# A change to a kernel

A Trainium2 kernel in raw Bass. Each change is traced through the code before it is run; then its result is given, and at the end why.

## The inputs

From the reference program:

~~~python
D_MODEL = 2048
BATCH = 1
SEQ = 256
DEPTH = 2
DEC_BATCH = 8
DEC_SEQ = 8
PAST_LEN = 2048
PAGE_SIZE = 128
N_META = 16
N_EVEN = (DEPTH + 1) // 2
N_ODD = DEPTH // 2
D_A = D_MODEL // 2
H_A = 8
BS_A = D_A // H_A
CONV_A = 4
C_RG = 8.0
D_B = D_MODEL // 2
H_B = 8
DK_B = D_B // H_B
DV_B = D_B // H_B
CHUNK_B = 64
LB_FLOOR = 1e-30
D_C = D_MODEL // 2
GROUP_C = 16
G_C = D_C // GROUP_C
P_C = 64
D_FF = ((8 * D_MODEL // 3 + 127) // 128) * 128
CONV_F = 3
EPS = 1e-6
EVEN_SPLITS = (D_A, D_A, D_B, D_B, D_B, D_B)
EVEN_SPLIT_IDX = tuple(int(v) for v in np.cumsum(EVEN_SPLITS)[:-1])
kernel_name = "hybrid_rglru_hgrn2_s5_convffn_step"
F32 = jnp.float32
~~~

The reference program's inputs, by name, type and shape:

~~~text
x_prompt: float32 [1, 256, 2048]
x_sample: float32 [8, 8, 2048]
state_a_conv: float32 [1, 8, 3, 1024]
state_a_h: float32 [1, 8, 1024]
state_b_S: float32 [1, 8, 8, 128, 128]
state_c_re: float32 [1, 8, 64, 64]
state_c_im: float32 [1, 8, 64, 64]
state_ffn_conv: float32 [2, 8, 2, 5504]
meta_tokens: float32 [16, 2048]
g_mix: float32 [2, 2048]
w_in_e: float32 [1, 2048, 6144]
conv_a_w: float32 [1, 4, 1024]
conv_a_b: float32 [1, 1024]
w_ra: float32 [1, 8, 128, 128]
b_ra: float32 [1, 8, 128]
w_ia: float32 [1, 8, 128, 128]
b_ia: float32 [1, 8, 128]
lam_a: float32 [1, 1024]
lb_logits: float32 [1, 1024]
gn_b: float32 [1, 1024]
w_out_e: float32 [1, 2048, 2048]
w_in_c: float32 [1, 2048, 1024]
lam_re: float32 [1, 64, 64]
lam_im: float32 [1, 64, 64]
log_dt: float32 [1, 64]
bmat_re: float32 [1, 64, 64, 16]
bmat_im: float32 [1, 64, 64, 16]
cmat_re: float32 [1, 64, 16, 64]
cmat_im: float32 [1, 64, 16, 64]
d_skip: float32 [1, 1024]
w_glu_v: float32 [1, 1024, 2048]
w_glu_g: float32 [1, 1024, 2048]
g_ffn: float32 [2, 2048]
w_up: float32 [2, 2048, 5504]
w_gate: float32 [2, 2048, 5504]
conv_f_w: float32 [2, 3, 5504]
conv_f_b: float32 [2, 5504]
w_down: float32 [2, 5504, 2048]
g_final: float32 [2048]
~~~

## The kernel

This version passes the check below. Parts that the changes do not touch are left out, as marked.

~~~python
import numpy as np
import concourse.bass as bass
from concourse import mybir
from contextlib import ExitStack
F32 = mybir.dt.float32
F32R = mybir.dt.float32r
U32 = mybir.dt.uint32
ALU = mybir.AluOpType
ACT = mybir.ActivationFunctionType
ds = bass.ds
P = 128
D = 2048
DC = D // P
META, SEQ = 16, 256
TP = META + SEQ
NS, LS = 8, 8
T = TP + NS * LS
DA = D // 2
HEADS = DA // P
FFC = 43
DFF = FFC * P
EPS = 1e-6
C_RG = 8.0
RING = 4
# ... lines 25 to 57 left out
PCOLS = _n
class Steps:
    def __init__(self, eng, sem):
        self.eng, self.sem, self.base, self.k, self.i, self.per = eng, sem, 0, 0, None, 0
    def then(self, ins):
        ins.then_inc(self.sem, 1)
        self.k += 1
        if self.i is None:
            self.eng.wait_ge(self.sem, self.base + self.k)
        else:
            self.eng.wait_ge(self.sem, self.i * self.per + (self.base + self.k))
# ... lines 69 to 77 left out
    def enter(self, i, per, first=0):
# ... lines 79 to 84 left out
class Phase:
# ... lines 86 to 94 left out
    def bank(self, r):
        return r % self.banks
def plan():
    out, t, g = {}, 0, 0
    rows = [("head", HEADS, 12, 6, 3), ("wout", 8, 4, 2, 2)]
# ... lines 100 to 122 left out
def build(nc, a, o):
    PH, _ = plan()
    ctx = ExitStack()
    with ctx:
        def sb(name, shape, dt=F32):
            return ctx.enter_context(nc.sbuf_tensor(name, shape, dt))
        def sem(name):
            return ctx.enter_context(nc.semaphore(name))
        X = sb("X", [P, DC, T])
# ... lines 132 to 134 left out
        prm = sb("prm", [P, PCOLS])
        ident = sb("ident", [P, P])
        ones = sb("ones", [P, P])
        masks = sb("masks", [P, 4])
        rs = sb("rs", [P, T])
        ssq = sb("ssq", [P, T])
        sq = sb("sq", [P, T])
        hlast = sb("hlast", [P, 1 + NS, HEADS])
        ncva = sb("ncva", [P, 1 + NS, 3, HEADS])
        tiny = sb("tiny", [P, 12, HEADS])
        rate, lbm, oml = tiny[:, 0, :], tiny[:, 1, :], tiny[:, 2, :]
# ... lines 146 to 153 left out
        h, at_u = place("h", [P, DC, 2, T], at_h, F32R)
        def union(at, *items):
            out = []
            for name, shape in items:
                t, at = place(name, shape, at)
                out.append(t)
            return out
        xin, rows = union(at_u, ("xin", [P, 3, D]), ("rows", [P, 9, P]))
        (XA, CT, IG, AA, HH, GA, Q, FZ, V, GB, SB, K, FM, QF, W, OB, TK, TV, TVM, WR, SS, SR, FE, FT, AT, AX, EM, M8) = union(
            at_u, ("XA", [P, 363]), ("CT", [P, 363]), ("IG", [P, T]), ("AA", [P, T]), ("HH", [P, T]), ("GA", [P, T]),
            ("Q", [P, T]), ("FZ", [P, T]), ("V", [P, T]), ("GB", [P, T]), ("SB", [P, T]), ("K", [P, 3 * P]),
            ("FM", [P, T]), ("QF", [P, T]), ("W", [P, T]), ("OB", [P, T]), ("TK", [P, 3, P]), ("TV", [P, 3, P]),
# ... lines 166 to 171 stand in the diff
            at_u, ("UP", [P, UPW]), ("CV", [P, UPW]), ("GT", [P, T]), ("AC", [P, T]),
            ("SF", [P, NS * 2, FFC]), ("NCF", [P, 1 + NS, 2, FFC]), ("srow", [P, 6, P]), ("orow", [P, 7, P]))
        xs, _ = place("xs", [P, 2, PAIRS, T], 0)
        U5, CTm, BTm, A5, A16, ys5, TT, cm5, m1v, st5, mp5 = union(
# ... lines 176 to 180 left out
        tw5, = union(at_btm + 4 * (16 * P + 2 * 4 * PAIRS), ("tw5", [P, 2, PAIRS, CH // 2]))
        fin5, = union(at_m1v, ("fin5", [P, 1 + NS, 2, PAIRS]))
        SC, = union(at_m1v + 4 * 2 * DVE_PAIRS * PCH, ("SC", [P, PCH, 2, PAIRS]))
        ZV, = union(at_h, ("ZV", [P, ZV_RING, 4, TP - CH]))
        ZP, = union(at_btm, ("ZP", [P, ZP_RING, 4, TP - CH]))
        io5o, = union(at_btm, ("io5o", [2 * PAIRS, 9, P]))
        r5, CN, CX, Bn, BX, B2, io5, zz = union(
            0, ("r5", [PAIRS, 16, P]), ("CN", [P, 2, 8, P5]), ("CX", [P, 2, 8, P]), ("Bn", [P, 2, PAIRS, C5]),
            ("BX", [P, 2, 8, P]), ("B2", [P, 2, PAIRS, C5]), ("io5", [2 * PAIRS, NS, P]), ("zz", [P, 4, PAIRS]))
        GS, VT = union(at_u, ("GS", [P, T]), ("VT", [P, T]))
        yg, yo = union(at_u, ("yg", [P, 2, T]), ("yo", [P, 3, D]))
        wide = [ctx.enter_context(nc.psum_tensor(f"banks{2 * i}", [P, 2, 512], F32)) for i in range(2)]
        bank = [wide[i // 2][:, i % 2, :] for i in range(4)]
        bank += [ctx.enter_context(nc.psum_tensor(f"bank{i}", [P, 512], F32)) for i in range(4, 8)]
# ... lines 195 to 201 stand in the diff
        SP = wide[0][:, :, 0:DVE_PAIRS * CH].rearrange("p r (q c) -> p r q c", c=CH)
        landed = [sem(f"landed{s}") for s in range(RING)]
        rounded = sem("rounded")
        split = sem("split")
        used = sem("used")
        evac = sem("evac")
        h_hi, h_lo = sem("h_hi"), sem("h_lo")
        act_hi, act_lo = sem("act_hi"), sem("act_lo")
        ssq_added = sem("ssq_added")
        ms_done = sem("ms_done")
        ms_inv = sem("ms_inv")
        rstd = sem("rstd")
        dchain, pchain = sem("dchain"), sem("pchain")
# ... lines 215 to 221 stand in the diff
        sg, sk, gated = sem("sg"), sem("sk"), sem("gated")
        lv_ready, lv_done, lv_taken = sem("lv_ready"), sem("lv_done"), sem("lv_taken")
        ks_end, tvm, masks_made = sem("ks_end"), sem("tvm"), sem("masks_made")
        conv_in, ct, xc, gates, gates_read = sem("conv_in"), sem("ct"), sem("xc"), sem("gates"), sem("gates_read")
# ... lines 226 to 241 left out
        rowsets = [
            [(a["g_mix"].rearrange("l (c p) -> (l c) p", p=P), 32), (a["g_ffn"].rearrange("l (c p) -> (l c) p", p=P), 32),
# ... lines 244 to 252 left out
        def x_columns(eng, g):
            xp, xsm = a["x_prompt"][0], a["x_sample"].rearrange("s t d -> (s t) d")
            cols = slice(g * (D // 4), (g + 1) * (D // 4))
            for t, r0, r1, src in ((0, 0, META, a["meta_tokens"]), (0, META, P, xp[0:P - META]), (1, 0, P, xp[P - META:2 * P - META]),
                                   (2, 0, META, xp[2 * P - META:SEQ]), (2, META, META + NS * LS, xsm)):
                eng.dma_start(xin[r0:r1, t, cols], src[:, cols]).then_inc(x_in[g], 16)
        def one(t, c):
            return t[:, ds(c, 1), :].rearrange("p a t -> p (a t)")
        def part(t, c, r):
            return t[:, ds(c, 1), r, :].rearrange("p a t -> p (a t)")
        def col(name, k=0):
            return prm[:, COL[name] + k:COL[name] + k + 1]
# ... lines 265 to 317 left out
        def _(e):
            e.dma_start(ident[:], a["c_ident"]).then_inc(consts_in, 16)
            for g in (0, 2, 3):
                x_columns(e, g)
            def load(ph, i, j, w, k0, kn, c):
                e.wait_ge(split, ph.tile(i, j) + 1)
                e.dma_start(raw[:, j % RING, 0:kn * P].rearrange("p (k n) -> p k n", k=kn),
                            w[k0 * P:(k0 + kn) * P, ds(c, P)].rearrange("(k p) n -> p k n", p=P)) \
                    .then_inc(landed[j % RING], 16)
            ph = ph_head = PH["head"]
            columns = [3 * DA, 2 * DA, 4 * DA, 0, 5 * DA, DA]
            for j in range(12):
                load(ph, 0, j, a["w_in_e"][0], 8 * (j % 2), 8, columns[j // 2])
                if j == RING - 1:
                    e.dma_start(masks[:], a["c_masks"]).then_inc(rows_in, 16)
                    for q, sets in enumerate(rowsets):
                        r = 0
                        for src, n in sets if q else ():
                            e.dma_start(rows[r:r + n, q, :], src).then_inc(rows_in, 16)
# ... lines 337 to 358 left out
            with e.Fori(0, 8) as i:
                for j in range(4):
                    load(PH["glu"], i, j, a["w_glu_v" if j % 2 == 0 else "w_glu_g"][0], 0, 8, i * (2 * P) + (j // 2) * P)
            ffn(1)
        @block.scalar
        def _(e):
            sc = nc.scalar
            def round_tile(ph, i, j):
                e.wait_ge(landed[j % RING], (ph.slot_use(i, j) + 1) * 16)
                e.wait_ge(used, ph.tile(i, j) + 1 + RING)
                sc.activation(wh[:, j % RING, :], raw[:, j % RING, :], ACT.Copy).then_inc(rounded, 1)
            def hi_of_x(ph, i, r, g, c):
                e.wait_ge(evac, ph.group(i, r) + 1 + BANK_CREDIT)
                sc.activation(part(h, c, 0), one(X, c), ACT.Copy, scale=prm[:, ds(c + g, 1)]).then_inc(h_hi, 1)
            def norm_root(n):
                e.wait_ge(ms_inv, n + 1)
                sc.activation(rs[:], rs[:], ACT.Sqrt).then_inc(rstd, 1)
            r = 0
            for src, n in rowsets[0]:
                e.dma_start(rows[r:r + n, 0, :], src).then_inc(gains_in, 16)
                r += n
            x_columns(e, 1)
            def row_columns(q):
# ... lines 382 to 409 stand in the diff
                for j in range(12):
# ... lines 411 to 418 stand in the diff
                        sc.activation(K[:, 0:T], FZ[:], ACT.Sigmoid, scale=-1.0).then_inc(sk, 1)
                    if j == 7:
                        e.wait_ge(conv_in, n)
                        sc.activation(CT[:, 0:360], XA[:, 3:363], ACT.Identity, scale=dcol("conv_a_w", i, 24),
                                      bias=dcol("conv_a_b", i)).then_inc(ct, 1)
                    if j == 8:
                        e.wait_ge(vt, n)
                        sc.activation(TV[:, 0:2, :], BO[:, 0:256].rearrange("p (a n) -> p a n", a=2), ACT.Copy)
                        sc.activation(TV[0:80, 2, :], BO[0:80, 256:384], ACT.Copy).then_inc(tv_copied, 1)
# ... lines 428 to 430 left out
                    if j == 10:
                        e.wait_ge(gates, n)
                        sc.activation(RT[:], BM[0][:, 0:T], ACT.Sigmoid, bias=dcol("b_ra", i))
                        sc.activation(IG[:], BM[1][:, 0:T], ACT.Sigmoid, bias=dcol("b_ia", i)).then_inc(gates_read, 1)
                        e.wait_ge(gates_read, n)
                        sc.activation(AA[:], RT[:], ACT.Exp, scale=tiny[:, 0, ds(i, 1)]).then_inc(aa, 1)
                        sc.activation(CT[:, 0:T], RT[:], ACT.Tanh, scale=tiny[:, 0, ds(i, 1)]).then_inc(th, 1)
                    if j == 11:
                        e.wait_ge(t_in, n)
                        sc.activation(RT[:], RT[:], ACT.Sqrt, scale=-1.0).then_inc(mu, 1)
            def end_of(i, j):
                n = i + 1
                if j == 0:
                    e.wait_ge(kt, n)
                    sc.activation(TK[:, 0:2, :], BM[0][:, 0:256].rearrange("p (a n) -> p a n", a=2), ACT.Copy)
                    sc.activation(TK[0:80, 2, :], BM[0][0:80, 256:384], ACT.Copy).then_inc(tk_copied, 1)
                    e.wait_ge(evac, ph.group(i, 5) + 1 + BANK_CREDIT)
                    sc.activation(GA[:], GA[:], ACT.Gelu_apprx_tanh).then_inc(ga, 1)
                if j == 1:
                    e.wait_ge(inter, n + 1)
                    sc.activation(OB[:], BO[:, 0:T], ACT.Copy)
                    sc.activation(W[:], BO[:, 0:T], ACT.Square).then_inc(oo, 1)
                    e.wait_ge(u_ready, n)
                    e.wait_ge(s_out, i * 32 + 16)
                    sc.activation(SR[:], BA[0][:, 0:P], ACT.Copy).then_inc(sr_copied, 1)
                if j == 2:
                    e.wait_ge(oa, n)
                    sc.activation(part(act, i * 2, 0), HH[:], ACT.Copy).then_inc(act_hi, 1)
# ... lines 459 to 461 left out
                if j == 6:
                    e.wait_ge(ob, n)
                    sc.activation(part(act, i * 2 + 1, 0), OB[:], ACT.Copy).then_inc(act_hi, 1)
# ... lines 465 to 471 left out
            first = PH["wout"]
# ... lines 473 to 488 left out
            def past_copied(l, qs):
                for q in qs:
                    w = min(P, 688 - q * P)
                    e.wait_ge(sf_t, l * 6 + q + 1)
                    sc.activation(SF.rearrange("p a f -> p (a f)")[:, q * P:q * P + w], TB[q % 4][:, 0:w], ACT.Copy).then_inc(sf_c, 1)
            def last_copied(l, qs):
                for q in qs:
                    w = min(P, 774 - q * P)
                    e.wait_ge(nc_t, 3 + l * 7 + q + 1)
                    sc.activation(orow[0:w, q, :], TB[q % 4][0:w, 0:P], ACT.Copy).then_inc(nc_c, 1)
            with e.Fori(2, 4) as i:
                wout(i)
            for q in range(3):
                w = (P, 216 - P, 72)[q]
                e.wait_ge(nc_t, q + 1)
                sc.activation(orow[0:w, q, :], TB[q][0:w, 0:P], ACT.Copy).then_inc(nc_c, 1)
# ... lines 505 to 515 left out
            def ffn(l, gnext):
                for p, (f0, n) in enumerate(PARTS):
                    ph = PH[f"up{l}{p}"]
                    cc = l * FFC + f0
                    def up(i, first=False):
                        for j in range(4):
# ... lines 522 to 524 left out
                            if j == 1:
                                e.wait_ge(up_in, i + (cc + 1))
                                sc.activation(CV[:, 0:UPW - 2], UP[:, 2:UPW], ACT.Identity,
                                              scale=dcol("conv_f_w", i, (l * 3 + 2) * FFC + f0),
# ... lines 529 to 532 left out
                            if j == 3:
                                e.wait_ge(prod, i + (cc + 1))
                                sc.activation(part(act, i, 0), AC[:], ACT.Copy).then_inc(act_hi, 1)
# ... lines 536 to 576 left out
            sc.activation(r5[:, 11, :], r5[:, 9, :], ACT.Sin, scale=0.5).then_inc(a5a, 1)
# ... lines 578 to 580 left out
            for k in range(PAIRS):
                e.wait_ge(x5, 8 * (k // 4) + k % 4 + 1)
                sc.activation(xs[:, 0, k, :], bank[k % 4][:, 0:T], ACT.Copy).then_inc(x5a, 1)
            for k, c in enumerate(YORDER):
# ... lines 585 to 587 left out
                sc.activation(act[:, c, 0, :], ys5[:, k % 2], ACT.Copy).then_inc(act_hi, 1)
            for s in range(9):
                e.wait_ge(fs_t, s + 1)
                sc.activation(io5o[:, s, :], BM[s % 2][0:2 * PAIRS, 0:P], ACT.Copy).then_inc(fs_c, 1)
# ... lines 592 to 596 left out
            def glu(i):
                for j in range(4):
                    round_tile(ph, i, j)
                    if j % 2:
                        e.wait_ge(used, ph.tile(i, j) + 1 + CREDIT)
                        sc.activation(GS[:], bank[j][:, 0:T], ACT.Sigmoid).then_inc(gsig, 1)
# ... lines 603 to 611 left out
            norm_root(NORMS["final"])
            e.wait_ge(out_dma, 16 * (STORES_A + 2 * STORES_F + STORES_C))
            for c in range(DC):
                e.wait_ge(y_t, c + 1)
                sc.activation(yo[:, 0:2, c * P:(c + 1) * P], bank[c % 2][:, 0:256].rearrange("p (a n) -> p a n", a=2), ACT.Copy)
                sc.activation(yo[0:64, 2, c * P:(c + 1) * P], bank[c % 2][0:64, 256:384], ACT.Copy).then_inc(y_c, 1)
                if c % 4 == 3:
                    c0, c1 = (c - 3) * P, (c + 1) * P
                    e.wait_ge(y_c, c + 1)
                    e.dma_start(o["y_prompt"][0, 0:P, c0:c1], yo[:, 0, c0:c1]).then_inc(out_dma, 16)
                    e.dma_start(o["y_prompt"][0, P:2 * P, c0:c1], yo[:, 1, c0:c1]).then_inc(out_dma, 16)
                    e.dma_start(o["y_sample"].rearrange("s t d -> (s t) d")[:, c0:c1], yo[0:64, 2, c0:c1]).then_inc(out_dma, 16)
            e.wait_ge(out_dma, 16 * (STORES_A + 2 * STORES_F + STORES_C + 12))
            e.wait_ge(s_out, 32 * HEADS + 16)
        @block.gpsimd
# ... lines 627 to 643 stand in the diff
                n = i + 1
                e.dma_start(WR[:, 0, :], a["w_ra"][0, ds(i, 1)].rearrange("a k n -> k (a n)")).then_inc(wr_in, 16)
                e.dma_start(WR[:, 1, :], a["w_ia"][0, ds(i, 1)].rearrange("a k n -> k (a n)")).then_inc(wr_in, 16)
                st.enter(i, POOL_HEAD)
                e.wait_ge(gated, n)
                for h in (1, 2, 4, 8, 16, 32, 64):
                    f = decays(h)[:, 0:level_cols(h) // h]
                    st.then(gp.tensor_tensor(decays(2 * h), f[:, 0::2], f[:, 1::2], ALU.mult))
                e.wait_ge(evac, PH["head"].group(i, 1) + 1 + BANK_CREDIT)
                e.wait_ge(inter, i + 1)
                gp.tensor_tensor(QF[:], Q[:], FM[:], ALU.mult).then_inc(lv_ready, 1)
                for s in range(1, NLV - 1):
# ... lines 656 to 658 left out
                    if h < 128:
                        q, k = halves_of(QF[:, 0:cols], h, 1), halves_of(K[:, 0:cols], h, 0)
                        gp.tensor_tensor(q, q, by(0), ALU.mult).then_inc(lv_ready, 1)
                        gp.tensor_tensor(k, k, by(1), ALU.mult).then_inc(lv_ready, 1)
                    else:
                        gp.tensor_tensor(K[:, 0:P], K[:, 0:P], decays(h)[:, 1:2].to_broadcast([P, P]), ALU.mult).then_inc(lv_ready, 1)
                    if s == 5:
# ... lines 666 to 668 left out
                        ends = st.mark(gp.tensor_tensor(FE[:], f, ones[:, 0:NS], ALU.mult))
# ... lines 670 to 672 left out
                gp.tensor_tensor(K[:, 0:TP - CH], K[:, 0:TP - CH], decays(CH)[:, PCH - 1:PCH].to_broadcast([P, TP - CH]), ALU.mult)                     .then_inc(ks_end, 1)
                st.need(ends)
                e.wait_ge(tv_copied, n)
                gp.tensor_tensor(TVM[0:80], TV[0:80, 2:3, :].to_broadcast([80, NS, P]),
                                 M8[0:80].unsqueeze(2).to_broadcast([80, NS, P]), ALU.mult).then_inc(tvm, 1)
                e.wait_ge(gates_read, n)
                st.then(gp.tensor_tensor(IG[:], IG[:], XC[:], ALU.mult))
                e.wait_ge(mu, n)
                gp.tensor_tensor(IG[:, 1:T], IG[:, 1:T], RT[:, 1:T], ALU.mult).then_inc(b_ready, 1)
                st.leave(HEADS)
            def squares(ph, groups, norm):
                e.wait_ge(ms_done, norm)
                st.then(gp.memset(ssq[:], 0.0))
                with e.Fori(0, ph.bodies) as i:
# ... lines 687 to 694 stand in the diff
                for q in range(6):
                    w = min(P, 688 - q * P)
                    e.dma_start(srow[0:w, q, :], src[q * P:q * P + w]).then_inc(sf_in, 16)
            e.wait_ge(act_lo, 2 * HEADS)
            e.wait_ge(s_out, 32 * HEADS + 16)
            load_past(0)
            squares(PH["wout"], (0, 1), 1)
            squares(PH["down02"], (0, 1), 2)
            e.wait_ge(evac, PH["win"].group(0, 0) + BANK_CREDIT)
# ... lines 704 to 706 left out
            for r, n in enumerate(("bmat_re", "bmat_im")):
                e.dma_start(Bn[:, r], a[n][0].rearrange("(q g) p c -> (g p) q c", g=2)).then_inc(in5, 16)
            for r, n in enumerate(("cmat_re", "cmat_im")):
                e.dma_start(CN[:, r], a[n][0].rearrange("(j g) c p -> (g c) j p", g=8)).then_inc(in5, 16)
            for r, n in enumerate(("state_c_re", "state_c_im")):
# ... lines 712 to 714 left out
            gp.tensor_copy(re[:, :, 0], A5[:, 0, 0, :])
# ... lines 716 to 728 left out
            gp.tensor_copy(A16[:, 1, 1, :], im[:, :, CH - 1]).then_inc(a16, 1)
# ... lines 730 to 733 left out
            gp.memset(mp5[:, 0, 0, 0:1], 0.0).then_inc(scan5p, 1)
# ... lines 735 to 737 left out
            for q in range(POOL_PAIRS):
                if q >= ZP_RING:
                    e.wait_ge(z_used, place_of(q - ZP_RING))
                spread(gp, ZP[:, q % ZP_RING], q, SC[:, 0:PCH - 1, :, q].rearrange("p c r -> p r c")).then_inc(zp_made, 1)
# ... lines 742 to 747 left out
        def _(e):
            v = nc.vector
            st = Steps(e, dchain)
            def split_tile(ph, i, j):
                e.wait_ge(rounded, ph.tile(i, j) + 1 + RING)
                v.tensor_tensor(wl[:, j % RING, :], raw[:, j % RING, :], wh[:, j % RING, :].bitcast(F32), ALU.subtract) \
                    .then_inc(split, 1)
            def multiplied(ph, i, j):
                e.wait_ge(used, ph.tile(i, j) + 1 + CREDIT)
            def lo_of_x(c, g, hn):
                e.wait_ge(h_hi, hn)
                hi = part(h, c, 0).bitcast(F32)
                v.scalar_tensor_tensor(out=part(h, c, 1), in0=one(X, c), scalar=prm[:, ds(c + g, 1)], in1=hi,
                                       op0=ALU.mult, op1=ALU.subtract).then_inc(h_lo, 1)
            def norm_inverse(n):
                e.wait_ge(ms_done, n + 1)
                st.then(v.tensor_scalar(rs[:], BO[:, 0:T], 1.0 / D, EPS, ALU.mult, ALU.add))
                v.reciprocal(rs[:], rs[:]).then_inc(ms_inv, 1)
                e.wait_ge(rstd, n + 1)
            v.memset(tiny[:, 11, 0:1], 0.0).then_inc(split, CREDIT)
            v.memset(tiny[:, 11, 1:2], 0.0).then_inc(used, CREDIT)
            v.memset(tiny[:, 11, 2:3], 0.0).then_inc(evac, BANK_CREDIT)
            v.memset(tiny[:, 11, 3:4], 0.0).then_inc(inter, 1)
            v.memset(tiny[:, 11, 4:5], 0.0).then_inc(s_done, NS)
            v.memset(tiny[:, 11, 5:6], 0.0).then_inc(s_out, 16)
            v.memset(ones[:], 1.0)
            v.memset(AT[:], 0.0)
            e.wait_ge(consts_in, 16)
            for w in EM_AT:
                n = P // (2 * w)
                at = EM_AT[w]
                st.then(v.tensor_reduce(EM[:, at:at + n], halves_of(ident[:], w, 0), mybir.AxisListType.X, ALU.add))
# ... lines 780 to 783 left out
            v.tensor_reduce(M8[:], ident[:, CH:CH + NS * LS].rearrange("p (m w) -> p m w", w=LS), mybir.AxisListType.X, ALU.add) \
                .then_inc(masks_made, 1)
            def split_first(j):
                e.wait_ge(rounded, j + 1)
# ... lines 788 to 828 stand in the diff
                v.tensor_tensor(dst, bank[ph.bank(r)][:, 0:T], rs[:], ALU.mult).then_inc(evac, 1)
                e.wait_ge(evac, ph.group(i, r) + 1 + BANK_CREDIT)
            def head(i, ended):
                n = i + 1
                def level(s):
# ... lines 834 to 839 left out
                    if h == 0:
                        v.copy_predicated(AT[:, 0:2 * P].rearrange("p (a n) -> p a n", a=2),
                                          ident[:].bitcast(U32).unsqueeze(1).to_broadcast([P, 2, P]),
                                          src[:, 0:2 * P].rearrange("p (a n) -> p a n", a=2)).then_inc(lv_taken, 1)
                        ins = v.copy_predicated(AT[0:80, 2 * P:T], ident[0:80, 0:80].bitcast(U32), src[0:80, 2 * P:T])
# ... lines 845 to 855 left out
                for j in range(12):
                    if ended and j == 0:
                        end_of(i - 1, -1)
                    if j == 2:
                        e.wait_ge(sk, n)
                        st.then(v.tensor_scalar(FM[:], FM[:], tiny[:, 2, ds(i, 1)], tiny[:, 1, ds(i, 1)], ALU.mult, ALU.add))
                        v.tensor_scalar(K[:, 0:T], K[:, 0:T], tiny[:, 2, ds(i, 1)], None, ALU.mult).then_inc(gated, 1)
                    if j in LV_HALF:
                        level(LV_HALF[j])
                    split_tile(ph, i, j)
                    if j in LV_END:
                        level(LV_END[j])
# ... lines 868 to 878 stand in the diff
                        multiplied(ph, i, 7)
                        pv = bank[ph.bank(3)][:, 0:T]
                        v.tensor_tensor(XA[:, 3:3 + TP], pv[:, 0:TP], rs[:, 0:TP], ALU.mult)
                        v.tensor_tensor(XAs[:, :, 3:3 + LS], samples(pv), samples(rs), ALU.mult).then_inc(evac, 1)
                        past = prm[:, COL["a_conv"]:COL["a_conv"] + 192].rearrange("p (s r c) -> p s r c", r=3, c=HEADS)
# ... lines 884 to 888 left out
                        for k in (2, 1):
                            st.then(v.scalar_tensor_tensor(out=CT[:, 0:360], in0=XA[:, k:k + 360], scalar=dcol("conv_a_w", i, 8 * k),
                                                           in1=CT[:, 0:360], op0=ALU.mult, op1=ALU.add))
                        v.scalar_tensor_tensor(out=XC[:, 0:TP], in0=XA[:, 0:TP], scalar=dcol("conv_a_w", i), in1=CT[:, 0:TP],
                                               op0=ALU.mult, op1=ALU.add)
                        v.scalar_tensor_tensor(out=samples(XC), in0=XAs[:, :, 0:LS], scalar=dcol("conv_a_w", i),
                                               in1=CTs[:, :, 0:LS], op0=ALU.mult, op1=ALU.add).then_inc(xc, 1)
# ... lines 896 to 913 left out
            def end_of(i, j):
# ... lines 915 to 930 left out
                if j == 3:
                    e.wait_ge(act_hi, i * 2 + 1)
                    v.tensor_tensor(part(act, i * 2, 1), HH[:], part(act, i * 2, 0).bitcast(F32), ALU.subtract).then_inc(act_lo, 1)
                if j == 5:
                    e.wait_ge(oms, n)
                    st.then(v.tensor_scalar(SB[:], BO[:, 0:T], 1.0 / P, EPS, ALU.mult, ALU.add))
                    v.reciprocal(SB[:], SB[:]).then_inc(oinv, 1)
                if j == 6:
# ... lines 939 to 942 left out
                    v.tensor_tensor(part(act, i * 2 + 1, 1), OB[:], part(act, i * 2 + 1, 0).bitcast(F32), ALU.subtract).then_inc(act_lo, 1)
# ... lines 944 to 948 left out
            def add_to_x(ph, i, r, j, g, norm, b=None):
                c = i * 2 + r
                multiplied(ph, i, j)
                v.tensor_tensor(one(X, c), one(X, c), bank[ph.bank(r) if b is None else b][:, 0:T], ALU.add).then_inc(evac, 1)
                if g is not None:
                    lo_of_x(c, g, i * 2 + (norm * DC + r + 1))
            first = PH["wout"]
# ... lines 956 to 970 left out
            def ffn(l, gnext, norm_next):
                for p, (f0, n) in enumerate(PARTS):
# ... lines 973 to 976 left out
                    def up(i, first=False):
                        for j in range(4):
# ... lines 979 to 986 left out
                            if j == 1:
# ... lines 988 to 999 left out
                                v.scalar_tensor_tensor(out=CV[:, 0:UPW - 2], in0=UP[:, 0:UPW - 2], scalar=w(i, 0),
                                                       in1=CV[:, 0:UPW - 2], op0=ALU.mult, op1=ALU.add).then_inc(cv2, 1)
                            if j == 3:
                                multiplied(ph, i, 3)
                                v.tensor_tensor(GT[:], bank[1][:, 0:T], rs[:], ALU.mult).then_inc(evac, 1)
# ... lines 1005 to 1010 left out
                                v.tensor_tensor(part(act, i, 1), AC[:], part(act, i, 0).bitcast(F32), ALU.subtract).then_inc(act_lo, 1)
# ... lines 1012 to 1117 left out
            for b in range(8):
                dst = (CTm if b < 4 else BTm)[:, b % 2 * 4:b % 2 * 4 + 4, b % 4 // 2, :]
                e.wait_ge(t5, b + 2)
                v.tensor_copy(dst, BM[(b + 1) % 2][:].rearrange("p (j n) -> p j n", j=4)).then_inc(c5, 1)
            e.wait_ge(t5, 10)
            v.tensor_copy(st5.rearrange("p s r k -> p (s r k)"), BM[1][:]).then_inc(c5, 1)
            e.wait_ge(c5, 10)
            for k in range(PAIRS):
                e.wait_ge(x5, 8 * (k // 4) + 4 + k % 4 + 1)
                v.tensor_copy(xs[:, 1, k, :], bank[4 + k % 4][:, 0:T]).then_inc(x5v, 1)
# ... lines 1128 to 1131 left out
            v.memset(tiny[:, 11, 6:7], 0.0).then_inc(scan5, 1)
# ... lines 1133 to 1156 left out
            def y_lo(k):
                c = YORDER[k]
                e.wait_ge(act_hi, 16 + FFC + k + 1)
                v.tensor_tensor(act[:, c, 1, :], ys5[:, k % 2], act[:, c, 0, :].bitcast(F32), ALU.subtract).then_inc(act_lo, 1)
# ... lines 1161 to 1174 left out
            with e.Fori(0, ph.bodies) as i:
                st.enter(i, 2)
                for j in range(4):
                    split_tile(ph, i, j)
                    if j % 2:
# ... lines 1180 to 1182 left out
                        v.tensor_tensor(one(X, c), one(X, c), VT[:], ALU.add).then_inc(evac, 2)
# ... lines 1184 to 1193 left out
        def _(e):
            pe = nc.tensor
            def tile(ph, i, j, kn, x, b, first, last, halfway=None, t0=0, before_last=None):
                e.wait_ge(split, ph.tile(i, j) + 1 + CREDIT)
                slot, out = j % RING, bank[b][:, t0:T]
                for k in range(kn):
# ... lines 1200 to 1203 left out
                    pe.matmul(out, whi, hi, start=first and k == 0, stop=False)
# ... lines 1205 to 1208 left out
                ins.then_inc(used, 1)
            def free(ph, i, r):
                e.wait_ge(evac, ph.group(i, r) + (1 + BANK_CREDIT - ph.banks))
            def from_h(k0):
                return lambda k: (h[:, k0 + k, 0, :], h[:, k0 + k, 1, :])
# ... lines 1214 to 1224 stand in the diff
            for c in range(DC):
# ... lines 1226 to 1241 stand in the diff
                if s == 0:
                    e.wait_ge(evac, ph_head.group(i, 1) + 1 + BANK_CREDIT)
                    e.wait_ge(gated, i + 1)
# ... lines 1245 to 1249 left out
                if h == 0:
                    for k, w in enumerate((P, P, T - 2 * P)):
# ... lines 1252 to 1262 left out
                ins.then_inc(lv_done, 1)
            def head(i, ended):
                n = i + 1
# ... lines 1266 to 1273 stand in the diff
                    elif j == 0 and ended:
# ... lines 1275 to 1282 stand in the diff
                        end_of(i - 1, j)
                    if j == 7:
                        if ended:
                            e.wait_ge(oinv, i)
                        e.wait_ge(evac, ph.group(i, 2) + 1 + BANK_CREDIT)
                        for k in range(3):
                            w = min(P, T - k * P)
                            ins = pe.transpose(BO[0:w, k * P:(k + 1) * P], V[:, k * P:k * P + w], ident[:])
                        ins.then_inc(vt, 1)
                    if j == 9:
                        e.wait_ge(xc, n)
                        e.wait_ge(wr_in, n * 32)
                        pe.matmul(BM[0][:, 0:T], WR[:, 0, :], XC[:], start=True, stop=True)
                        pe.matmul(BM[1][:, 0:T], WR[:, 1, :], XC[:], start=True, stop=True).then_inc(gates, 1)
            def keys_turned(i):
                e.wait_ge(ks_end, i + 1)
                e.wait_ge(gates_read, i + 1)
                for k in range(3):
                    w = min(P, T - k * P)
                    ins = pe.transpose(BM[0][0:w, k * P:(k + 1) * P], K[:, k * P:k * P + w], ident[:])
                ins.then_inc(kt, 1)
            def end_of(i, j):
                n = i + 1
                if j == 0:
# ... lines 1307 to 1315 left out
                    for u in range(NS):
                        c0 = TP + u * LS
# ... lines 1318 to 1330 left out
                if j == 5:
                    e.wait_ge(oo, n)
                    pe.matmul(BO[:, 0:T], ones[:], W[:], start=True, stop=True).then_inc(oms, 1)
# ... lines 1334 to 1357 left out
            def past_turned(l, qs):
                for q in qs:
# ... lines 1360 to 1362 left out
                    pe.transpose(TB[q % 4][:, 0:w], srow[0:w, q, :], ident[0:w, 0:w]).then_inc(sf_t, 1)
            def last_turned(l, qs):
                flat = NCF.rearrange("p s r f -> p (s r f)")
                for q in qs:
# ... lines 1367 to 1369 left out
                    pe.transpose(TB[q % 4][0:w, 0:P], flat[:, q * P:q * P + w], ident[:]).then_inc(nc_t, 1)
# ... lines 1371 to 1373 left out
            for q, src in enumerate((flatn[:, 0:P], flatn[:, P:216], hlast.rearrange("p s c -> p (s c)"))):
                pe.transpose(TB[q][0:src.shape[1], 0:P], src, ident[:]).then_inc(nc_t, 1)
# ... lines 1376 to 1383 left out
            def ffn(l):
                split_h = DC * (2 if l == 0 else 4)
                for p, (f0, n) in enumerate(PARTS):
                    ph = PH[f"up{l}{p}"]
                    def up(i, first=False):
                        for j in range(4):
                            if j % 2 == 0:
                                free(ph, i, j // 2)
                            if first and j < 2:
                                e.wait_ge(h_lo, split_h - (DC // 2 if j == 0 else 0))
# ... lines 1394 to 1425 left out
            def win(i, first=False):
                for j in range(4):
                    if j % 2 == 0:
                        free(ph, i, j // 2)
                    if first and j < 2:
                        e.wait_ge(h_lo, 3 * DC - (DC // 2 if j == 0 else 0))
# ... lines 1432 to 1456 left out
            e.wait_ge(evac, PH["glu"].group(0, 0) + BANK_CREDIT)
# ... lines 1458 to 1499 left out
            for s in range(9):
                if s >= 2:
                    e.wait_ge(fs_c, s - 1)
                pe.transpose(BM[s % 2][0:2 * PAIRS, 0:P], fin5[:, s].rearrange("p r q -> p (r q)"), ident[:]).then_inc(fs_t, 1)
# ... lines 1504 to 1534 left out
def kernel(**inputs):
# ... lines 1536 to 1538 left out
    rows = np.arange(P)
# ... lines 1540 to 1549 left out
~~~

## The check

Each version is built for the chip and then run in the instruction-level simulator with its race detector on. The run must end, and the outputs must be finite and agree with the reference within bounds. A version can fail by a data race, a semaphore race, a deadlock, NaN or inf, wrong values, a read of memory that it has not written, or a refusal by the build. The simulator fills memory that was never written with NaN and refuses most reads of bytes that still belong to an earlier tile.

## Change 1, to the kernel above

~~~diff
--- before.py
+++ after.py
@@ -166,6 +166,7 @@
             ("TVM", [P, NS, P]), ("WR", [P, 2, P]), ("SS", [P, NS, P]), ("SR", [P, P]), ("FE", [P, NS]),
             ("FT", [P, 368]), ("AT", [P, T]), ("AX", [P, P + 2 * CH]), ("EM", [P, 339]), ("M8", [P, NS]))
         slot_bytes = 2 * T * 4
+        sqj, tsq, tss, DG = union(0, ("sqj", [P, 3, 4, D // 4]), ("tsq", [P, 3, 4]), ("tss", [P, 4]), ("DG", [P, 3, P]))
         XC, RT = union(14 * slot_bytes, ("XC", [P, T]), ("RT", [P, T]))
         UPW = 2 + TP + NS * (2 + LS)
         UP, CV, GT, AC, SF, NCF, srow, orow = union(
@@ -195,7 +196,8 @@
         BA = (bank[3], bank[4])
         BM = (bank[5], bank[6])
         BO = bank[7]
-        XB = (*bank[0:5], BO)
+        XB = (*bank[1:5], bank[6], bank[0])
+        RB = (bank[5], bank[3], bank[4], bank[6])
         TB = bank[4:8]
         m0v, sumv = wide
         A5v = BO[:, 0:4 * DVE_PAIRS].rearrange("p (k r q) -> p k r q", k=2, r=2)
@@ -215,7 +217,7 @@
         consts_in, gains_in, rows_in = sem("consts_in"), sem("gains_in"), sem("rows_in")
         x_in = [sem(f"x_in{g}") for g in range(4)]
         rows_t, rows_c = sem("rows_t"), sem("rows_c")
-        x_t, x_c = sem("x_t"), sem("x_c")
+        x_t, tok_sq, diag_made = sem("x_t"), sem("tok_sq"), sem("diag_made")
         once = sem("once")
         lam_v, lam_a = sem("lam_v"), sem("lam_a")
         out_dma = sem("out_dma")
@@ -382,28 +384,33 @@
                 w = (80, 86, 86, 86, 86, 88, 64, 96, 96)[q]
                 c0 = (0, 80, 166, 252, 338, 424, 512, 576, 672)[q]
                 e.wait_ge(rows_t, q + 1)
-                sc.activation(prm[:, c0:c0 + w], BM[q % 2][:, 0:w], ACT.Copy).then_inc(rows_c, 1)
+                sc.activation(prm[:, c0:c0 + w], RB[q % 4][:, 0:w], ACT.Copy).then_inc(rows_c, 1)
             def round_first(j):
                 e.wait_ge(landed[j], 16)
                 sc.activation(wh[:, j, :], raw[:, j, :], ACT.Copy).then_inc(rounded, 1)
             row_columns(0)
             e.wait_ge(rows_c, 1)
-            for c in range(DC):
-                e.wait_ge(x_t, c + 1)
-                sc.activation(X[:, c, :], XB[c % 6][:, 0:T], ACT.Copy).then_inc(x_c, 1)
-                sc.activation(h[:, c, 0, :], XB[c % 6][:, 0:T], ACT.Copy, scale=col("g_mix", c)).then_inc(h_hi, 1)
-                if c in (9, 12):
-                    round_first((c - 9) // 3)
+            for g in range(4):
+                for c in range(4 * g, 4 * g + 4):
+                    e.wait_ge(x_t, c + 1)
+                    sc.activation(h[:, c, 0, :], XB[c % 6][:, 0:T], ACT.Copy, scale=col("g_mix", c)).then_inc(h_hi, 1)
+                if g >= 2:
+                    round_first(g - 2)
+                e.wait_ge(x_in[g], 80)
+                for t, n in enumerate((P, P, T - 2 * P)):
+                    ins = sc.activation(sqj[0:n, t, g, :], xin[0:n, t, g * (D // 4):(g + 1) * (D // 4)], ACT.Square,
+                                        accum_out=tsq[0:n, t, g:g + 1])
+                ins.then_inc(tok_sq, 1)
+            e.wait_ge(used, RING)
+            for j in (2, 3):
+                round_first(j)
+            norm_root(0)
             for q in range(1, 9):
                 row_columns(q)
             e.wait_ge(rows_c, 9)
-            e.wait_ge(used, RING)
-            for j in (2, 3):
-                round_first(j)
             e.wait_ge(lam_v, 1)
             sc.activation(tiny[:, 4, :], tiny[:, 3, :], ACT.Exp, scale=-1.0)
             sc.activation(tiny[:, 6, :], tiny[:, 5, :], ACT.Exp).then_inc(lam_a, 1)
-            ph = ph_head = PH["head"]
             ph = ph_head = PH["head"]
             def head(i, ended):
                 n = i + 1
@@ -411,8 +418,6 @@
                     round_tile(ph, i, j)
                     if ended:
                         end_of(i - 1, j)
-                    if j == 1 and not ended:
-                        norm_root(0)
                     if j == 1:
                         e.wait_ge(evac, ph.group(i, 0) + 1 + BANK_CREDIT)
                         sc.activation(FM[:], FZ[:], ACT.Sigmoid).then_inc(sg, 1)
@@ -627,17 +632,9 @@
         def _(e):
             gp = nc.gpsimd
             st = Steps(e, pchain)
-            def square(xc, first):
-                if first:
-                    gp.tensor_tensor(ssq[:], xc, xc, ALU.mult).then_inc(ssq_added, 1)
-                else:
-                    st.then(gp.tensor_tensor(sq[:], xc, xc, ALU.mult))
-                    gp.tensor_tensor(ssq[:], ssq[:], sq[:], ALU.add).then_inc(ssq_added, 1)
-            for c in range(DC):
-                e.wait_ge(x_c, c + 1)
-                if c:
-                    e.wait_ge(ssq_added, c)
-                square(X[:, c, :], c == 0)
+            def square(xc):
+                st.then(gp.tensor_tensor(sq[:], xc, xc, ALU.mult))
+                gp.tensor_tensor(ssq[:], ssq[:], sq[:], ALU.add).then_inc(ssq_added, 1)
             e.wait_ge(once, 1)
             e.wait_ge(rows_t, 9)
             with e.Fori(0, HEADS) as i:
@@ -687,8 +684,8 @@
                     st.enter(i, 2)
                     for r in range(2):
                         e.wait_ge(evac, ph.group(i, groups[r]) + 1 + BANK_CREDIT)
-                        e.wait_ge(ssq_added, i * 2 + (norm * DC + r))
-                        square(one(X, i * 2 + r), False)
+                        e.wait_ge(ssq_added, i * 2 + ((norm - 1) * DC + r))
+                        square(one(X, i * 2 + r))
                     st.leave(ph.bodies)
             def load_past(l):
                 src = a["state_ffn_conv"][l].rearrange("s r (c p) -> (s r c) p", p=P)
@@ -788,41 +785,49 @@
                 v.tensor_tensor(wl[:, j, :], raw[:, j, :], wh[:, j, :].bitcast(F32), ALU.subtract).then_inc(split, 1)
             for c in range(DC):
                 e.wait_ge(h_hi, c + 1)
-                v.scalar_tensor_tensor(out=h[:, c, 1, :], in0=X[:, c, :], scalar=col("g_mix", c), in1=h[:, c, 0, :].bitcast(F32),
-                                       op0=ALU.mult, op1=ALU.subtract).then_inc(h_lo, 1)
+                v.tensor_copy(X[:, c, :], XB[c % 6][:, 0:T])
+                v.scalar_tensor_tensor(out=h[:, c, 1, :], in0=XB[c % 6][:, 0:T], scalar=col("g_mix", c),
+                                       in1=h[:, c, 0, :].bitcast(F32), op0=ALU.mult, op1=ALU.subtract).then_inc(h_lo, 1)
                 if c in (11, 14):
                     split_first((c - 11) // 3)
-            e.wait_ge(x_t, DC)
+            e.wait_ge(tok_sq, 4)
+            v.tensor_reduce(tss[:, 0:2], tsq[:, 0:2, :], mybir.AxisListType.X, ALU.add)
+            st.then(v.tensor_reduce(tss[0:80, 2:3], tsq[0:80, 2:3, :], mybir.AxisListType.X, ALU.add))
+            for t, n in enumerate((P, P, T - 2 * P)):
+                ins = v.tensor_scalar(DG[0:n, t, 0:n], ident[0:n, 0:n], tss[0:n, t:t + 1], None, ALU.mult)
+            ins.then_inc(diag_made, 1)
             v.memset(XA[:, 0:3], 0.0)
             v.memset(K[:, T:3 * P], 0.0).then_inc(once, 1)
             for j in (2, 3):
                 split_first(j)
+            norm_inverse(0)
             lam = prm[:, COL["lam_a"]:COL["lam_a"] + HEADS]
             lb = prm[:, COL["lb"]:COL["lb"] + HEADS]
             e.wait_ge(rows_c, 9)
             st.then(v.scalar_tensor_tensor(out=tiny[:, 3, :], in0=lam, scalar=-1.0, in1=lam, op0=ALU.mult, op1=ALU.max))
             v.tensor_tensor(tiny[:, 5, :], lb, lb, ALU.subtract).then_inc(lam_v, 1)
             e.wait_ge(lam_a, 1)
-            st.then(v.tensor_scalar(tiny[:, 7, :], tiny[:, 4, :], 2.0, None, ALU.add))
-            st.then(v.reciprocal(tiny[:, 7, :], tiny[:, 7, :]))
-            st.then(v.tensor_tensor(tiny[:, 7, :], tiny[:, 7, :], tiny[:, 4, :], ALU.mult))
-            st.then(v.tensor_tensor(tiny[:, 8, :], tiny[:, 7, :], tiny[:, 7, :], ALU.mult))
-            st.then(v.tensor_scalar(tiny[:, 9, :], tiny[:, 8, :], 1.0 / 17, None, ALU.mult))
-            for m in (15, 13, 11, 9, 7, 5, 3):
-                st.then(v.scalar_tensor_tensor(out=tiny[:, 9, :], in0=tiny[:, 9, :], scalar=1.0 / m, in1=tiny[:, 8, :],
-                                               op0=ALU.add, op1=ALU.mult))
-            st.then(v.scalar_tensor_tensor(out=tiny[:, 9, :], in0=tiny[:, 9, :], scalar=1.0, in1=tiny[:, 7, :],
-                                           op0=ALU.add, op1=ALU.mult))
-            st.then(v.tensor_scalar(tiny[:, 10, :], lam, -1.0, 0.0, ALU.mult, ALU.max))
-            st.then(v.scalar_tensor_tensor(out=tiny[:, 9, :], in0=tiny[:, 9, :], scalar=2.0, in1=tiny[:, 10, :],
-                                           op0=ALU.mult, op1=ALU.add))
-            st.then(v.tensor_scalar(rate, tiny[:, 9, :], -C_RG, None, ALU.mult))
             st.then(v.reciprocal(tiny[:, 5, :], tiny[:, 6, :]))
             st.then(v.tensor_tensor(tiny[:, 5, :], tiny[:, 5, :], tiny[:, 6, :], ALU.mult))
             st.then(v.tensor_tensor(tiny[:, 5, :], tiny[:, 5, :], tiny[:, 5, :], ALU.subtract))
             st.then(v.tensor_scalar(tiny[:, 5, :], tiny[:, 5, :], 0.0, 1.0, ALU.max, ALU.min))
             st.then(v.tensor_scalar(lbm, tiny[:, 5, :], 1e-30, None, ALU.max))
             st.then(v.tensor_scalar(oml, tiny[:, 5, :], -1.0, 1.0, ALU.mult, ALU.add))
+            def decay_rates():
+                st.then(v.tensor_scalar(tiny[:, 7, :], tiny[:, 4, :], 2.0, None, ALU.add))
+                st.then(v.reciprocal(tiny[:, 7, :], tiny[:, 7, :]))
+                st.then(v.tensor_tensor(tiny[:, 7, :], tiny[:, 7, :], tiny[:, 4, :], ALU.mult))
+                st.then(v.tensor_tensor(tiny[:, 8, :], tiny[:, 7, :], tiny[:, 7, :], ALU.mult))
+                st.then(v.tensor_scalar(tiny[:, 9, :], tiny[:, 8, :], 1.0 / 17, None, ALU.mult))
+                for m in (15, 13, 11, 9, 7, 5, 3):
+                    st.then(v.scalar_tensor_tensor(out=tiny[:, 9, :], in0=tiny[:, 9, :], scalar=1.0 / m, in1=tiny[:, 8, :],
+                                                   op0=ALU.add, op1=ALU.mult))
+                st.then(v.scalar_tensor_tensor(out=tiny[:, 9, :], in0=tiny[:, 9, :], scalar=1.0, in1=tiny[:, 7, :],
+                                               op0=ALU.add, op1=ALU.mult))
+                st.then(v.tensor_scalar(tiny[:, 10, :], lam, -1.0, 0.0, ALU.mult, ALU.max))
+                st.then(v.scalar_tensor_tensor(out=tiny[:, 9, :], in0=tiny[:, 9, :], scalar=2.0, in1=tiny[:, 10, :],
+                                               op0=ALU.mult, op1=ALU.add))
+                st.then(v.tensor_scalar(rate, tiny[:, 9, :], -C_RG, None, ALU.mult))
             ph = ph_head = PH["head"]
             def take(i, dst, r):
                 multiplied(ph, i, 2 * r + 1)
@@ -868,11 +873,11 @@
                     if ended:
                         end_of(i - 1, j)
                     if j == 1:
-                        if not ended:
-                            norm_inverse(0)
                         take(i, FZ[:], 0)
                     if j == 3:
                         take(i, Q[:], 1)
+                        if not ended:
+                            decay_rates()
                     if j == 5:
                         take(i, V[:], 2)
                     if j == 7:
@@ -1214,11 +1219,17 @@
             def from_act(k0):
                 return lambda k: (act[:, k0 + k, 0, :], act[:, k0 + k, 1, :])
             def mean_squares(n):
-                e.wait_ge(ssq_added, (n + 1) * DC)
+                e.wait_ge(ssq_added, n * DC)
                 pe.matmul(BO[:, 0:T], ones[:], ssq[:], start=True, stop=True).then_inc(ms_done, 1)
+            def token_mean_squares():
+                e.wait_ge(diag_made, 1)
+                e.wait_ge(masks_made, 1)
+                for t, n in enumerate((P, P, T - 2 * P)):
+                    ins = pe.matmul(BO[:, t * P:t * P + n], ones[0:n, :], DG[0:n, t, 0:n], start=True, stop=True)
+                ins.then_inc(ms_done, 1)
             def rows_turned(q):
                 w = (80, 86, 86, 86, 86, 88, 64, 96, 96)[q]
-                pe.transpose(BM[q % 2][:, 0:w], rows[0:w, q, :], ident[0:w, 0:w]).then_inc(rows_t, 1)
+                pe.transpose(RB[q % 4][:, 0:w], rows[0:w, q, :], ident[0:w, 0:w]).then_inc(rows_t, 1)
             e.wait_ge(consts_in, 16)
             e.wait_ge(gains_in, 48)
             rows_turned(0)
@@ -1226,16 +1237,11 @@
                 if c % 4 == 0:
                     e.wait_ge(x_in[c // 4], 80)
                 if c >= 6:
-                    e.wait_ge(h_hi, c - 5)
+                    e.wait_ge(h_lo, c - 5)
                 for t in range(3):
                     n = (P, P, T - 2 * P)[t]
                     ins = pe.transpose(XB[c % 6][:, t * P:t * P + n], xin[0:n, t, c * P:(c + 1) * P], ident[0:n, 0:n])
                 ins.then_inc(x_t, 1)
-            e.wait_ge(rows_in, 16 * 16)
-            for q in range(1, 9):
-                if q >= 2:
-                    e.wait_ge(rows_c, q - 1)
-                rows_turned(q)
             ph = ph_head = PH["head"]
             def level(i, s):
                 h, out = LEVELS[s], BA[s % 2]
@@ -1266,8 +1272,11 @@
                 for j in range(12):
                     if j % 2 == 0:
                         free(ph, i, j // 2)
-                    if not ended and j < 2:
-                        e.wait_ge(h_lo, 8 * (j + 1))
+                    if not ended and j == 0:
+                        e.wait_ge(h_lo, DC - 4)
+                    if not ended and j == 1:
+                        token_mean_squares()
+                        e.wait_ge(h_lo, DC)
                     half = None
                     if j in LV_HALF:
                         half = lambda: level(i, LV_HALF[j])
@@ -1275,8 +1284,11 @@
                         half = lambda: keys_turned(i - 1)
                     tile(ph, i, j, 8, from_h(8 * (j % 2)), ph.bank(j // 2), j % 2 == 0, j % 2 == 1, half)
                     if not ended and j == 1:
-                        e.wait_ge(masks_made, 1)
-                        mean_squares(0)
+                        e.wait_ge(rows_in, 16 * 16)
+                        for q in range(1, 9):
+                            if q >= 5:
+                                e.wait_ge(rows_c, q - 3)
+                            rows_turned(q)
                     if j in LV_END:
                         level(i, LV_END[j])
                     if ended:
~~~

### Trace

1. Hunks, in order.
 - `sqj, tsq, tss, DG = union(0, ...)`: new SBUF views at offset 0.
 - `XB` becomes banks 1,2,3,4,6,0. `RB` is banks 5,3,4,6.
 - Semaphore `x_c` goes; `tok_sq` and `diag_made` come.
 - ScalarE: `row_columns` reads `RB[q % 4]`; the copy to `X` goes; `Square` with `accum_out` per column group; `round_first` and `norm_root(0)` move before rows 1..8.
 - ScalarE head: `norm_root(0)` leaves j=1.
 - GpSimd: the first squares loop goes; `ssq_added` counts shift by DC.
 - VectorE: copies `X` from PSUM, forms lo from PSUM, reduces `tsq`, builds `DG`, runs `norm_inverse(0)` early; `decay_rates` moves to j=3 of head 0.
 - PE: `mean_squares` waits n*DC; `token_mean_squares`; `RB` in `rows_turned`; the ring wait becomes `h_lo`; rows 1..8 move after tile j=1; j=0 waits DC-4.

2. Space at offset 0. `sqj` is 3*4*512*4 = 24576 bytes, `tsq` 48, `tss` 16, `DG` 1536: about 26176. `XC` starts at 14*2688 = 37632, so they stay apart. Does `act` slot 0 get written while these are live? Its first write, `part(act, i * 2, 0)`, is in `end_of`, after head 0. `DG` is read by PE before `ms_done`; VectorE waits for that, then ScalarE through `ms_inv`. Closed by `e.wait_ge(ms_inv, n + 1)`. The lines that place `act` and the weight rings are left out.

3. Transpose ring. c=0..5 use banks 1,2,3,4,6,0; c=6 reuses bank 1 and waits `h_lo` >= 1; c=11 reuses bank 0 and waits 6; c=15 uses bank 4 and waits 10. VectorE waits `h_hi` c+1, then runs `tensor_copy(X...)` and the lo instruction, which carries `h_lo`. VectorE is strict FIFO, so that increment covers the copy as well as ScalarE's read through `h_hi`. ScalarE and VectorE do not meet on one bank: VectorE starts on c after ScalarE finished c, and ScalarE returns to the bank only at c+6. The lo instruction has one PSUM tensor input, within the PSUM page's limit.

4. First tile. Does PE write bank 0 while a transpose there is still being read? Bank 0's last transpose is c=11, read out at `h_lo` 12, and `e.wait_ge(h_lo, DC - 4)` is exactly 12. Tile 0 needs chunks 0..7, so 8 would do for data. Tile 1 reads chunks 8..15 after `h_lo` 16. Groups 1 and 2 write later still.

5. Deadlock in the first part. `split_first(0)` after c=11 waits `rounded` 1, which ScalarE gives after c=8..11. `split_first(1)` after c=14 waits `rounded` 2, given only after c=15's `h_hi`. Can ScalarE reach c=15 while VectorE is held after c=14? It needs `x_t` 16; PE's c=15 needs `h_lo` 10, already given. No cycle. The squares of g wait only `x_in[g]` >= 80, five DMAs of 16 each.

6. Deadlock in the second part. ScalarE: `tok_sq` 4, `used` >= RING from the initial credit, `round_first(2)` and `(3)`, then `norm_root(0)`. VectorE: `tok_sq` 4, `diag_made`, `once`, split 2 and 3 on `rounded` 3 and 4 (issued before `norm_root`), then `ms_done`. PE: tile 0, `diag_made`, `ms_done`, tile 1 on split 1. VectorE gives `ms_inv`, ScalarE `rstd`, and both go on to rows. PE sends rows 1..8 after tile 1; the row DMAs leave SP after load j=3, whose wait is `split` >= 4, met by the credit. No cycle. The `used` wait cannot be met first by PE's tiles, since those need a split issued by VectorE after its credit.

7. Rows ring. q=1..8 use banks 3,4,6,5,3,4,6,5. q=1,2,3 rest on `h_lo` 16 (last transposes c=14,15,10). q=4 rewrites bank 5, whose row 0 was read before `rows_c` 1, which precedes every `h_hi`. q=5 waits `rows_c` 2 = row 1 copied; q=8 waits 5 = row 4 copied. Levels later write banks 3 and 4: `e.wait_ge(gated, i + 1)` in level 0 follows VectorE's `rows_c` 9 wait. Closed.

8. Reuse of `xin` and `rows`. `XA` starts the union and `K` lies at 15040..16576, both inside `xin` (24576 bytes). The wait on `x_t` before `memset(XA...)` is gone. All 16 `h_hi` waits imply `x_t` 16, and `tok_sq` 4 covers ScalarE's square reads. `rows` spans 24576..29184; `WR` begins at 29120, and GpSimd's DMA waits `rows_t` 9. `TV` is written only after `vt`, later in PE order. Closed.

9. Norm arithmetic. `tsq[0:n, t, g]` is the sum over 512 columns, and four g cover 2048. For t=2 only 80 partitions are written, and the reduce reads `tsq[0:80, 2:3, :]`. `tss` columns 0:1 come from an earlier instruction without its own wait; the next reduce is waited by `st.then`, and in-order completion covers both. `DG[0:n, t, 0:n]` is fully written. `ones[0:n, :]` transposed times the diagonal puts token j's sum in column j of every partition: columns 0..335 of BO. Three `start=True` products touch disjoint columns; the PSUM page says the flag clears bits, not data, and nothing accumulates. `norm_inverse` then divides by D.

10. Is `accum_out` an overwrite or an addition to stale bytes? The ScalarE tables page says results are added into the engine's accumulator; the Trainium skill does not say what happens to old destination bytes. Each slot is written once and named as an output, with nothing in the call naming a prior value to add. A small doubt stays.

11. `ssq_added`. Norm 1's squares now start at (1-1)*16 = 0, with i*2+r up to 15; `mean_squares(1)` waits 16. Norm 2 starts at 16 and ends at 32, waited as 2*16. `memset(ssq)` comes before the first use, after `ms_done` >= norm. GpSimd no longer reads the early `X`; its later readers follow `evac` increments by VectorE, which wrote `X`.

12. `decay_rates`. It reads `tiny[:, 4, :]` (after `lam_a`) and `lam`. `rate` is first read by ScalarE at j=10 behind `gates`, which depends on VectorE's `xc` after j=3. `lbm` and `oml` are still made before j=2. Rows 7..10 are touched by nothing else printed. The extra `st.then` calls sit in the `not ended` head. The lines calling it and its `enter` are left out; `end_of` already makes the two kinds of head differ.

13. BO. `norm_inverse(0)` reads it before VectorE's first `take`. The next printed PE write there, `vt` at j=7, waits `evac` of group 2, after that read.

14. Weighing. No certain fault was found. The riskiest new access is tile 0's write of bank 0 while transposes 12..15 are still being drained, closed by `e.wait_ge(h_lo, DC - 4)`. Residual doubt lies in `accum_out` and the unseen arena and step bookkeeping. The forecast is a pass.

Verdict before the run: it passes the check (chance of passing: 86 in 100).

### Result

The version passed the check. It also gave the right result on a Trainium2 chip.

## Why change 1 passed

A near version failed with a data race:

~~~text
PsumBankConflict: PSUM bank conflict (core 0): PE WRITE(banks2) and the earlier Activation READ(banks2) both use PSUM bank 3, partitions 0-31, and nothing orders them: the earlier instruction is Activation instruction #9 and engine PE is only synchronized with Activation instructions through #0.
Prior Instruction I-899 : ACT Activation wait:S[rows_t]>=1 out=[dt.float32@prm_set:[[768, 128], [1, 80]]] in=[dt.float32@banks2_set+512:[[1024, 128], [1, 80]], 0, 1, 0] func=ActivationFunctionType.Copy  update:S[rows_c]++1
[cut]
~~~

From that version to this one:

~~~diff
--- before.py
+++ after.py
@@ -198,5 +198,5 @@
         BO = bank[7]
         XB = (*bank[1:5], bank[6], bank[0])
-        RB = bank[3:7]
+        RB = (bank[5], bank[3], bank[4], bank[6])
         TB = bank[4:8]
         m0v, sumv = wide
@@ -785,7 +785,6 @@
                 v.tensor_tensor(wl[:, j, :], raw[:, j, :], wh[:, j, :].bitcast(F32), ALU.subtract).then_inc(split, 1)
             for c in range(DC):
-                e.wait_ge(x_t, c + 1)
+                e.wait_ge(h_hi, c + 1)
                 v.tensor_copy(X[:, c, :], XB[c % 6][:, 0:T])
-                e.wait_ge(h_hi, c + 1)
                 v.scalar_tensor_tensor(out=h[:, c, 1, :], in0=XB[c % 6][:, 0:T], scalar=col("g_mix", c),
                                        in1=h[:, c, 0, :].bitcast(F32), op0=ALU.mult, op1=ALU.subtract).then_inc(h_lo, 1)
~~~

The easiest place to break is the start. PE turns row 0, then fills six banks with transposes c=0..5, and no wait on a reader of those banks holds them, because the ring wait stands under `if c >= 6`; the `x_in` waits cover only the loads.

In the near version `RB = bank[3:7]` put row 0 in bank 3, which is also `XB[2]`. The message names ScalarE's copy to `prm`, waiting on `rows_t` >= 1, and a PE write to `banks2`, bank 3. That write is likely the c=2 transpose. PE was synchronised with ScalarE only through instruction #0, and the copy is #9.

Here `RB = (bank[5], bank[3], bank[4], bank[6])` puts row 0 in bank 5, which `XB` lacks. Row 4 is the next printed write there. It follows `e.wait_ge(rows_c, 1)` on ScalarE, then `h_hi`, then PE's `h_lo` wait of DC. Rows 1, 2 and 3 reuse banks 3, 4 and 6, last used by c=14, 15 and 10, all drained by `h_lo` 16.

The other differing line is `e.wait_ge(h_hi, c + 1)`, now ahead of VectorE's copy. It keeps that PSUM read off the bank ScalarE is reading. The message does not show that pair. The PSUM page states the rule: two engines on one bank and quadrant must be ordered, reads against reads included.

The trace in hindsight. The forecast was right. Steps 3 and 7 decided it: the `h_lo` ring, VectorE behind `h_hi`, and the row ring with q=4 closed through `rows_c` 1. The trace never asked whether row 0's bank meets the unguarded transposes c=0..5, the near version's fault; step 1 only lists the two bank sets. Step 14 ranked bank 0 riskiest instead. The result settles step 10's doubt: `accum_out` does not add NaN left in unwritten `tsq`. Steps 2, 6, 12 and 13 leaned partly on left-out lines: the arena, the credit's value, the caller of head 0 and other writers of BO.

To carry over. When PSUM banks are reassigned among early users of one engine, check the first, unguarded trips of each ring against every other ring's first bank, and order any two engines that read one bank.
